# A change to a kernel

A Trainium2 kernel in raw Bass. Each change is traced through the code before it is run; then its result is given, and at the end why.

## The inputs

From the reference program:

~~~python
D_MODEL = 1024
BATCH = 1
SEQ = 256
DEPTH = 2
CHUNK = 64
N_MIXERS = 2
MIX_WIDTH = D_MODEL // 2
SGU_CHUNK = 128
SGU_HEADS = 4
SGU_HEAD_DIM = MIX_WIDTH // SGU_HEADS
CONV_WIDTH = 3
N_MEM = 256
XA_HEADS = 4
XA_HEAD_DIM = MIX_WIDTH // XA_HEADS
N_EXPERTS = 16
N_GROUPS = 4
GROUP_SIZE = N_EXPERTS // N_GROUPS
TOP_K = 2
D_EXPERT = D_MODEL // 2
N_A = (DEPTH + 1) // 2
N_B = DEPTH // 2
ALPHA = (2 * DEPTH) ** 0.25
BETA = (8 * DEPTH) ** -0.25
LN_EPS = 1e-5
H_A = 8
NOPE = 64
ROPE_D = 32
V_A = 64
Q_LORA = 256
KV_LORA = 128
W_A = H_A * V_A
H_B = 8
HD_B = 64
W_B = H_B * HD_B
H_C = 8
HD_C = 64
W_C = H_C * HD_C
DECAY_LORA = 64
AAA_LORA = 64
MV_LORA = 32
SHIFT_COLS = 3 * W_C + DECAY_LORA + AAA_LORA
ROPE_THETA = 10000.0
Q_BLOCK = 128
RWKV_DECAY_SCALE = 0.606531
GN_EPS = 64e-5
EPS = 1e-6
NEG_INF = -1e30
IN_SIZES = (Q_LORA, KV_LORA, ROPE_D, W_A,
            W_B, W_B, W_B, H_B, W_B,
            SHIFT_COLS, W_C,
            3 * D_MODEL)
IN_COLS = sum(IN_SIZES)
def setup_inputs(seed=0):
    out = dict(first_inputs(seed))
    for name, value in second_inputs(seed + 1).items():
        if name != "x":
            out[name + "_2"] = value
    return out
def setup_inputs(seed=0):
    import zlib
    import numpy as np
    out = dict(_drawn_inputs(seed))
    spreads = {}
    factors = {'sgu_ln_g': 3.352,
     'sgu_b': 2.82,
     'mla_qa_g_2': 8.0,
     'mla_kva_g_2': 8.0,
     'mla_q_g_2': 8.0,
     'mla_knope_g_2': 8.0,
     'mla_krope_g_2': 8.0,
     'fox_q_g_2': 8.0,
     'fox_k_g_2': 8.0,
     'rwkv_k_k_2': 4.502,
     'rwkv_lnx_g_2': 6.327,
     'rwkv_lnx_b_2': 6.379}
    for name, (base, spread) in spreads.items():
        noise = np.random.default_rng([zlib.crc32(name.encode()), seed]).standard_normal(out[name].shape)
        drawn = base * np.exp(spread * noise) if base else spread * noise
        out[name] = __import__('jax').numpy.asarray(drawn.astype(out[name].dtype))
    for name, factor in factors.items():
        out[name] = (out[name] * factor).astype(out[name].dtype)
    return out
~~~

## The kernel

This version passes the check below. Parts that the changes do not touch are left out, as marked.

~~~python
import concourse.bass as bass
from concourse import mybir
from contextlib import ExitStack
P = 128
T = 256
TT = T // P
D = 1024
KD = D // P
MIX = 512
KM = MIX // P
NHX = 4
XSCALE = P ** -0.5
# ... lines 13 to 22 left out
LAT = 416
CH = 64
DECAY = -0.606531
SLOT = 4096
# ... lines 27 to 29 left out
GSIGS = NG + 1
GROUP_SLOTS = (("gate", 0), ("up", 0), ("gate", 1), ("up", 1), ("down", 0), ("gate", 2), ("up", 2), ("down", 1),
# ... lines 32 to 38 stand in the diff
C_SCAN = C_CAUSAL + 3 * P
C_COS = C_SCAN + 4 * P
# ... lines 41 to 49 left out
R_SGUG, R_SGUB, R_SGUBIAS, R_RB = 0, MIX, 2 * MIX, 3 * MIX
# ... lines 51 to 53 left out
for _name, _n in (("norm", D), ("qa", 256), ("kva", 128), ("q", QK), ("kn", NOPE), ("kr", ROPE), ("fq", HC),
                  ("fk", HC), ("bf", NH), ("lg", MIX), ("lb", MIX)):
    ROWS[_name] = (NROWS, _n)
    NROWS += _n
def two_blocks(nc, x0, x0T, memT0, sguT, wfirst0, wfirst1, wmoe, wsecond, wff, lora, rw, consts, colp, rowa, lnrows, rows2, out):
# ... lines 59 to 62 left out
    MUL, ADD, SUB, MAX, MIN = ALU.mult, ALU.add, ALU.subtract, ALU.max, ALU.min
    ctx = ExitStack()
    with ctx:
# ... lines 66 to 68 left out
        def sem(name):
            if name not in semaphores:
                semaphores[name] = ctx.enter_context(nc.semaphore(name))
            return semaphores[name]
        def v3(ap, a):
            return ap.rearrange("p (a b) -> p a b", a=a)
# ... lines 75 to 82 left out
        xT = v3(wide[:, TT * D:SLOT], KD)
# ... lines 84 to 86 left out
        ARENA = 24240
        arena = sb("arena", ARENA)
        banks = [ctx.enter_context(nc.psum_tensor(f"bank{b}", [P, 512], f32)) for b in range(8)]
# ... lines 90 to 123 left out
        S_MARK = small[:, 600:604]
# ... lines 125 to 150 left out
        gates = c2(2, 4, T)
        sh = c2(13, T)
        rlT, klT, vlT = sh[:, 0:4, :], sh[:, 4:8, :], sh[:, 8:12, :]
        lora_sb = c2(1152)
        wup, vdown, vup = lora_sb[:, 0:512], v3(lora_sb[:, 512:640], 4), lora_sb[:, 640:1152]
        wff_sb = c2(KD, NH)
        oT = c2(4, T)
        vfirst = c2(4, T)
        merged = y_nat
        base2 = c2.at
        ca = Carve(base2)
        pcol = ca(2, T + 1)
        cnat = ca(TT, LAT)
        dcol = v3(arena[:, ca.at - TT * LAT:ca.at - TT * LAT + 2 * T], 2)
        cT = ca(3, T)
        PT = v3(arena[:, ca.at - 3 * T:ca.at], 2)
# ... lines 167 to 171 left out
        sq = Pm.rearrange("p a b -> p (a b)")
        sgm = v3(qTt.rearrange("p a b -> p (a b)"), TT)
        cr = Carve(base2)
        t_at = cr.at
        lw, cum, pp, pinv, pex, aa, kk, km, t1 = (cr(4, P) for _ in range(9))
        ci = Carve(t_at)
        Tm, TTm, Xm, Nl = (ci(2, 4, P) for _ in range(4))
        rk = cr(4, P)
        tw = cr(P)
        NTm, MTm, AkT, AbT = (cr(2, 4, P) for _ in range(4))
# ... lines 182 to 187 stand in the diff
        v_mid = flat2(t1)[0:32, 0:T]
        nuT = v3(arena[:, t_at + 5 * 512:t_at + 7 * 512], 4)
        vdiff = v3(arena[:, t_at:t_at + 2 * 512], 4)
        Wn, mv = flat2(Xm[:, 0, :, :]), flat2(Xm[:, 1, :, :])
        uv, yv = flat2(Nl[:, 0, :, :]), flat2(Nl[:, 1, :, :])
# ... lines 193 to 203 left out
        bank_full = [sem(f"bank_full{b}") for b in range(8)]
        bank_free = [sem(f"bank_free{b}") for b in range(8)]
        dve_step, act_step = sem("dve_step"), sem("act_step")
        class Counts:
# ... lines 208 to 210 left out
            def next(self, name):
                self.seen[name] = self.seen.get(name, 0) + 1
                return self.seen[name]
            def sends(self, s):
                first = 1 if s in bank_free else 0
                self.sent[s.name] = self.sent.get(s.name, first) + 1
                self.last, self.value = s, self.sent[s.name]
                return 1
# ... lines 219 to 225 left out
            def reuse(self, b):
                self.uses[b] += 1
                return self.uses[b]
            def used(self, b):
                return self.uses[b] + 1
# ... lines 231 to 237 left out
        def _(sp):
            n = 0
            def load(src, width):
# ... lines 241 to 244 left out
                sp.dma_start(ring[:, s * SLOT:s * SLOT + width], src).then_inc(sem(f"ring_full{s}"), 16)
# ... lines 246 to 280 left out
        def _(pool):
            pool.wait_ge(sem("memT_loaded"), 16)
            pool.dma_start(xT, x0T).then_inc(sem("xT_loaded"), 16)
# ... lines 284 to 289 left out
            for n in range(2 * DEPTH):
# ... lines 291 to 293 left out
                if n % 2 == 0:
                    with pool.Fori(0, NG) as j:
                        pool.wait_ge(sem("h_ready"), j * GS + (HSIGS * (n // 2) + 1))
                        pool.wait_ge(sem("silu_done"), j * GS + (HSIGS * (n // 2) + 1))
                        nc.gpsimd.tensor_copy(now_flat, xg_flat[:, bass.ds(j * (KD * P), KD * P)]).then_inc(sem("tokens_ready"), 1)
# ... lines 299 to 304 left out
        def _(pe_eng):
            pe = TensorCounts()
            def mark(ins, full):
                if full is not None:
                    ins.then_inc(bank_full[full], 1)
# ... lines 310 to 312 left out
            def mm(o, lhsT, rhs, start=True, stop=True, full=None, loose=False):
                mark(nc.tensor.matmul(o, lhsT, rhs, start=start, stop=stop, skip_group_check=loose), full)
            def tr(o, i, full=None):
                mark(nc.tensor.transpose(o, i, ident), full)
            def slot(width=SLOT):
                pe.close()
                n = pe.slots
                pe.slots, pe.open = n + 1, True
                pe_eng.wait_ge(sem(f"ring_full{n % RING}"), 16 * (n // RING + 1))
                return ring[:, (n % RING) * SLOT:(n % RING) * SLOT + width]
            def transpose_tokens(src, first, second):
                for g, b in enumerate((0, 5, 1, 6)):
                    tt, half = g // 2, g % 2
                    if g == 0:
                        pe_eng.wait_ge(sem(first), pe.next(first))
# ... lines 328 to 338 left out
            def proj_T(w, rhsT, bs, tiles=4):
                for m in range(tiles):
                    b = bs[m // 2]
                    if m % 2 == 0:
                        pe_eng.wait_ge(bank_free[b], pe.reuse(b))
                        bank = banks[b]
                    for k in range(KD):
                        end = k == KD - 1 and (m % 2 == 1 or m == tiles - 1)
                        mm(bank[:, (m % 2) * T:(m % 2 + 1) * T], w[:, k, m * P:(m + 1) * P], rhsT[:, k, :],
                           start=k == 0, stop=k == KD - 1, full=b if end else None)
            def proj(w, lT, bs, n=512, kt=KD, at=0):
                for tt in range(TT):
                    pe_eng.wait_ge(bank_free[bs[tt]], pe.reuse(bs[tt]))
                    bank = banks[bs[tt]]
                    for k in range(kt):
                        mm(bank[:, 0:n], lT[:, k, tt * P:(tt + 1) * P], w[:, k, at:at + n], start=k == 0, stop=k == kt - 1,
                           full=bs[tt] if k == kt - 1 else None)
            def wslot():
                return v3(slot(), KD)
# ... lines 358 to 580 left out
            def apply(vn):
                for h in range(NH):
# ... lines 583 to 587 left out
                    for t in range(3):
                        tr(bank[:, t * P:(t + 1) * P], Pm[:, h, t * P:(t + 1) * P], full=b if t == 2 else None)
                    pe_eng.wait_ge(bank_free[b], pe.used(b))
                    ob = h // 2
                    if h % 2 == 0:
                        pe_eng.wait_ge(bank_free[ob], pe.reuse(ob))
# ... lines 594 to 600 stand in the diff
                pe_eng.wait_ge(bank_free[2], pe.used(2))
                pe_eng.wait_ge(bank_free[3], pe.used(3))
                for n in range(2):
                    proj(w, oT, (n, 2 + n), kt=KM, at=n * 512)
            def merge_gates():
                for n in range(2):
                    proj(wslot(), xT, (5, 6))
            for l in range(DEPTH):
                transpose_tokens(y_nat, "h_first", "h_ready2")
                pe_eng.wait_ge(sem("lora_loaded"), 32 * (l + 1))
                proj(v3(slot(KD * LAT), KD), xT, (0, 1), n=LAT)
                pe_eng.wait_ge(bank_free[4], pe.reuse(4))
                bank = banks[4]
                for tt in range(TT):
# ... lines 615 to 620 stand in the diff
                    pe_eng.wait_ge(bank_free[b], pe.reuse(b))
                    bank = banks[b]
                    for k in range(n):
                        for tt in range(TT):
                            tr(bank[:, k * T + tt * P:k * T + (tt + 1) * P], cnat[:, tt, (at + k) * P:(at + k + 1) * P],
# ... lines 626 to 628 left out
                w = v3(slot(1536), 2)
# ... lines 630 to 637 left out
                w = slot(1024)
                for n in range(2):
                    for tt in range(TT):
                        b = 5 + (2 * n + tt) % 3
                        pe_eng.wait_ge(bank_free[b], pe.reuse(b))
                        bank = banks[b]
# ... lines 644 to 650 stand in the diff
                lf = ffn[:, 0:TT * NH]
                pe_eng.wait_ge(bank_free[4], pe.reuse(4))
# ... lines 653 to 656 left out
                proj(wslot(), xT, (0, 1))
                proj(wslot(), xT, (2, 3))
                proj(wslot(), xT, (5, 6))
                proj_T(wslot(), xT, (5, 6))
                apply(vn2[0])
                proj_T(wslot(), xT, (5, 6))
# ... lines 663 to 681 stand in the diff
                        for j in range(2):
                            mm(bank[:, j * T:(j + 1) * T], vup[0:32, (2 * g + j) * P:(2 * g + j + 1) * P], v_mid,
# ... lines 684 to 689 stand in the diff
                    for j in range(4):
                        mm(bank[:, j * P:(j + 1) * P], wup[0:64, j * P:(j + 1) * P], tw[0:64, :], full=0 if j == 3 else None)
                    pe_eng.wait_ge(bank_free[1], pe.reuse(1))
                    bank = banks[1]
                    for j in range(4):
                        mm(bank[:, j * P:(j + 1) * P], wup[64:128, j * P:(j + 1) * P], sh[64:128, 12, tok], full=1 if j == 3 else None)
                    pe_eng.wait_ge(sem("ksq_ready"), pe.next("ksq_ready"))
# ... lines 697 to 702 stand in the diff
                        for b, left, right in ((0, aa, pex), (1, pinv, pex), (2, pinv, pp), (3, aa, pp)):
                            pe_eng.wait_ge(bank_free[b], pe.reuse(b))
# ... lines 705 to 713 left out
                    for b, src in ((5, vlT[:, :, tok]), (6, pex), (7, pp), (5, cum), (3, lw)):
                        pe_eng.wait_ge(bank_free[b], pe.reuse(b))
                        bank = banks[b]
                        for j in range(4):
                            tr(bank[:, j * P:(j + 1) * P], src[:, j, :], full=b if j == 3 else None)
                    for par in range(2):
# ... lines 720 to 722 left out
                        for j in range(4):
                            tr(bank[:, j * P:(j + 1) * P], TTm[:, par, j, :], full=par if j == 3 else None)
# ... lines 725 to 800 left out
                    for h in range(NH):
                        par, j = h % 2, h // 2
                        o = hc(bank, h)
                        mm(o, AkT[:, par, j, :], hc(Vn, h), stop=False, loose=True)
                        mm(o, AbT[:, par, j, :], hc(uv, h), start=False, stop=False, loose=True)
                        for c in range(2):
                            g = 2 * tt + c
# ... lines 808 to 820 stand in the diff
                pe.close()
        @block.scalar
        def _(act_eng):
            act = Counts()
            act.shifts = 0
            def copy_out(o, b, bank_ap, func=ACT.Copy):
                act_eng.wait_ge(bank_full[b], act.next(("full", b)))
                nc.scalar.activation(o, bank_ap, func).then_inc(bank_free[b], act.sends(bank_free[b]))
            def roots(n):
                act_eng.wait_ge(sem("var_ready"), act.next("var_ready"))
                nc.scalar.activation(S_VAR[:, 0:n], S_VAR[:, 0:n], ACT.Sqrt).then_inc(sem("std_ready"), act.sends(sem("std_ready")))
            def turned_x():
                for g, b in ((1, 5), (3, 6)):
                    copy_out(xT[:, 4:8, (g // 2) * P:(g // 2 + 1) * P], b, v3(banks[b][:, :], 4))
            def two_tiles(dst, b, m, func=ACT.Copy):
                copy_out(dst[:, 2 * m:2 * m + 2, :], b, v3(banks[b][:, :], 2), func)
            for i in range(DEPTH):
# ... lines 838 to 842 left out
                if i == 0:
# ... lines 844 to 846 left out
                    act_eng.wait_ge(bank_full[5], act.next(("full", 5)))
                    nc.scalar.activation(vv[:, 1, :], banks[5][:, :], ACT.Gelu).then_inc(bank_free[5], act.sends(bank_free[5]))
                    act_eng.wait_ge(act.last, act.value)
                    nc.scalar.activation(S_MARK[:, 0:1], vv[:, 1, 0:1], ACT.Copy).then_inc(sem("gelu_done"), act.sends(sem("gelu_done")))
                    roots(2)
                else:
# ... lines 853 to 856 left out
                    act_eng.wait_ge(act.last, act.value)
                    nc.scalar.activation(S_MARK[:, 0:1], cgT[:, 3, 0:1], ACT.Copy).then_inc(sem("gelu_done"), act.sends(sem("gelu_done")))
                for h in range(NHX):
                    act_eng.wait_ge(sem("max_ready"), act.next("max_ready"))
# ... lines 861 to 875 left out
                act_eng.wait_ge(bank_full[5], act.next(("full", 5)))
                nc.scalar.activation(S_SC, banks[5][:, 0:TT * NE], ACT.Sigmoid).then_inc(bank_free[5], act.sends(bank_free[5]))
                act_eng.wait_ge(act.last, act.value)
                nc.scalar.activation(S_MARK[:, 1:2], S_SC[:, 0:1], ACT.Copy).then_inc(sem("scores_ready"), act.sends(sem("scores_ready")))
                for k, b in ((1, 5), (3, 6), (5, 7), (7, 5)):
                    copy_out(xg[:, :, k, :], b, v3(banks[b][:, :], NG))
                act_eng.wait_ge(act.last, act.value)
                nc.scalar.activation(S_MARK[:, 2:3], S_SC[:, 0:1], ACT.Silu).then_inc(sem("silu_done"), 1)
                for tt in range(TT):
                    copy_out(put[:, tt, :, :], 6 + tt, v3(banks[6 + tt][:, :], NG))
                act_eng.wait_ge(sem("spill_known"), i + 1)
                spilt = act_eng.value_load(spill_info[0:1, 0:1], min_val=0, max_val=NG)
                nc.scalar.activation(S_MARK[:, 3:4], S_SC[:, 0:1], ACT.Copy).then_inc(sem("og0_ready"), 1)
                def group_gates(kind, j, layer, sums):
                    before = j * GS + NE * layer
                    def silu(e):
                        act_eng.wait_ge(sem(kind + "gate_full"), before + (e + 1))
                        act_eng.wait_ge(sem(kind + "h_ready"), before + (layer + 1 + e))
                        nc.scalar.activation(sg, banks[5][:, :], ACT.Silu).then_inc(sem(kind + "silu_done"), 1)
                    def turned(e):
                        act_eng.wait_ge(sem(kind + "hT_full"), before + (e + 1))
                        nc.scalar.activation(hT[:, e % 2, :, :], v3(banks[6][:, :], KM), ACT.Copy).then_inc(sem(kind + "hT_ready"), 1)
# ... lines 898 to 902 left out
                    act_eng.wait_ge(sem(kind + "down_full"), j + (NG * layer + 1))
                    nc.scalar.activation(sums, banks[7][:, :], ACT.Copy).then_inc(sem(kind + "og0_ready"), 1)
# ... lines 905 to 907 left out
                with act_eng.If(spilt > 0):
                    kind = f"spill{i}_"
                    act_eng.wait_ge(sem(kind + "gathered"), 1)
                    for half in range(2):
                        nc.scalar.activation(xg_now[:, 4 * half:4 * half + 4, :], v3(banks[4 + half][:, :], 4), ACT.Copy).then_inc(sem(kind + "copied"), 1)
                    nc.scalar.activation(S_CGS, banks[6][:, 0:GS], ACT.Copy).then_inc(sem(kind + "copied"), 1)
                    nc.scalar.activation(S_MARK[:, 2:3], S_SC[:, 0:1], ACT.Silu).then_inc(sem(kind + "silu_done"), 1)
                    nc.scalar.activation(S_MARK[:, 3:4], S_SC[:, 0:1], ACT.Copy).then_inc(sem(kind + "og0_ready"), 1)
                    nc.scalar.activation(put_spill, v3(banks[7][:, 0:T], TT), ACT.Copy).then_inc(sem(kind + "tokens_ready"), 1)
                    group_gates(kind, 0, 0, og_spill[:, 0:512])
                roots(2)
            def shifted_in(n):
                for m in range(2):
                    act_shift(5 + m, 2)
            def act_shift(b, tiles):
                if act.shifts:
                    act_eng.wait_ge(sem("shift_done"), act.next("shift_done"))
                act.shifts += 1
                act_eng.wait_ge(bank_full[b], act.next(("full", b)))
                nc.scalar.activation(pcol[:, 0:tiles, 1:T + 1], v3(banks[b][:, 0:tiles * T], tiles), ACT.Copy).then_inc(bank_free[b], act.sends(bank_free[b]))
                act_eng.wait_ge(act.last, act.value)
                nc.scalar.activation(S_MARK[:, 0:1], pcol[:, tiles - 1, T:T + 1], ACT.Copy).then_inc(sem("shift_in"), act.sends(sem("shift_in")))
# ... lines 930 to 936 left out
            def softmax():
                for half in range(2):
                    act_eng.wait_ge(sem("max_ready"), act.next("max_ready"))
                    for h in range(4):
                        for tt in range(TT):
                            at = half * 8 + tt * 4 + h
                            span = Pm[:, half * 4 + h, 0:P] if tt == 0 else Pm[:, half * 4 + h, P:3 * P]
# ... lines 944 to 949 left out
            def merge_sigmoid():
                for n in range(2):
                    for tt in range(TT):
                        copy_out(sgm[:, tt, n * 512:(n + 1) * 512], 5 + tt, banks[5 + tt][:, :], ACT.Sigmoid)
                act_eng.wait_ge(act.last, act.value)
                nc.scalar.activation(S_MARK[:, 0:1], sgm[:, 1, D - 1:D], ACT.Copy).then_inc(sem("sgm_ready"), act.sends(sem("sgm_ready")))
            for l in range(DEPTH):
                roots(2)
# ... lines 958 to 963 stand in the diff
                act_eng.wait_ge(act.last, act.value)
                nc.scalar.activation(lfe, lfe, ACT.Ln, bias=1.0).then_inc(sem("gates_ln"), act.sends(sem("gates_ln")))
                for n in range(2):
                    for tt in range(TT):
                        b = 5 + (2 * n + tt) % 3
                        act_eng.wait_ge(bank_full[b], act.next(("full", b)))
                        kv = v3(banks[b][:, :], 4)
                        nc.scalar.activation(kn[:, tt, 4 * n:4 * n + 4, 0:NOPE], kv[:, :, 0:NOPE], ACT.Copy).then_inc(act_step, act.sends(act_step))
                        nc.scalar.activation(vn2[0][:, tt, 4 * n:4 * n + 4, :], kv[:, :, NOPE:P], ACT.Copy).then_inc(bank_free[b], act.sends(bank_free[b]))
# ... lines 973 to 979 stand in the diff
                for tt in range(TT):
# ... lines 981 to 984 left out
                shifted_in(2)
                act_shift(7, 1)
                turned_qk(FOXK)
                softmax()
# ... lines 989 to 995 stand in the diff
                for tt in range(TT):
                    tok = slice(tt * P, (tt + 1) * P)
                    act_eng.wait_ge(sem("shift_all"), act.next("shift_all"))
                    nc.scalar.activation(tw[0:64, :], sh[0:64, 12, tok], ACT.Tanh).then_inc(sem("tw_ready"), act.sends(sem("tw_ready")))
                    act_eng.wait_ge(sem("wa_in"), act.next("wa_in"))
                    nc.scalar.activation(flat2(lw), flat2(lw), ACT.Sigmoid).then_inc(act_step, act.sends(act_step))
                    nc.scalar.activation(flat2(aa), flat2(aa), ACT.Sigmoid).then_inc(sem("wa_ready"), act.sends(sem("wa_ready")))
                    act_eng.wait_ge(sem("ksum_ready"), act.next("ksum_ready"))
                    nc.scalar.activation(flat2(t1), flat2(t1), ACT.Sqrt).then_inc(sem("knorm_ready"), act.sends(sem("knorm_ready")))
                    act_eng.wait_ge(sem("cum_ready"), act.next("cum_ready"))
# ... lines 1006 to 1012 stand in the diff
                            copy_out(Xm[:, par, :, :], 5 + par, v3(banks[5 + par][:, :], 4))
# ... lines 1014 to 1016 left out
                merge_sigmoid()
                turned_x()
        @block.vector
        def _(dve_eng):
# ... lines 1021 to 1024 left out
            def copy_out(o, b, bank_ap):
                dve_eng.wait_ge(bank_full[b], dve.next(("full", b)))
                v.tensor_copy(o, bank_ap).then_inc(bank_free[b], dve.sends(bank_free[b]))
            def turned_x():
                for g, b in ((0, 0), (2, 1)):
                    copy_out(xT[:, 0:4, (g // 2) * P:(g // 2 + 1) * P], b, v3(banks[b][:, :], 4))
# ... lines 1031 to 1044 left out
            def layer_norm(src, dst, g, b, first, end):
# ... lines 1046 to 1049 left out
                v.scalar_tensor_tensor(dst[:, 0, :], src[:, 0, :], S_RSTD[:, 0:1], b, MUL, ADD).then_inc(sem(first), dve.sends(sem(first)))
                v.scalar_tensor_tensor(dst[:, 1, :], src[:, 1, :], S_RSTD[:, 1:2], b, MUL, ADD).then_inc(sem(end), dve.sends(sem(end)))
            def two_tiles(dst, b, m):
                copy_out(dst[:, 2 * m:2 * m + 2, :], b, v3(banks[b][:, :], 2))
            for i in range(DEPTH):
                if i:
                    turned_x()
                if i == 0:
# ... lines 1058 to 1068 left out
                    for c in range(TT):
                        dve_eng.wait_ge(bank_full[c], dve.next(("full", c)))
# ... lines 1071 to 1074 left out
                else:
# ... lines 1076 to 1078 left out
                    for m in range(2):
                        dve_eng.wait_ge(bank_full[m], dve.next(("full", m)))
# ... lines 1081 to 1109 left out
                for n in range(2):
                    for tt in range(TT):
                        b = n + 2 * tt
                        dve_eng.wait_ge(bank_full[b], dve.next(("full", b)))
# ... lines 1114 to 1130 left out
                def ranks(vals, a, dst):
# ... lines 1132 to 1142 left out
                    v.tensor_reduce(dst, v3(gt, a * GS), AX, ADD).then_inc(dve_step, dve.sends(dve_step))
# ... lines 1144 to 1148 left out
                dve_eng.wait_ge(bank_full[0], dve.next(("full", 0)))
# ... lines 1150 to 1203 left out
                for b in range(4):
                    half = slice((b % 2) * 512, (b % 2 + 1) * 512)
                    dve_eng.wait_ge(bank_full[b], dve.next(("full", b)))
                    v.scalar_tensor_tensor(y_nat[:, b // 2, half], x_nat[:, b // 2, half], ALPHA, banks[b][:, :], MUL, ADD).then_inc(bank_free[b], dve.sends(bank_free[b]))
# ... lines 1208 to 1211 left out
            def squares(src, a, n, dst):
# ... lines 1213 to 1215 left out
                v.tensor_reduce(dst, s, AX, ADD).then_inc(dve_step, dve.sends(dve_step))
# ... lines 1217 to 1227 left out
            def rope(src, dst, nh):
# ... lines 1229 to 1231 left out
                t = [v4(sq[:, k * n:(k + 1) * n], TT, nh) for k in range(4)]
# ... lines 1233 to 1239 left out
                    t = [bc(s, P, TT, NH, HALF) for s in t]
                v.tensor_tensor(dst[:, :, :, 0:HALF], t[0], t[1], SUB).then_inc(dve_step, dve.sends(dve_step))
                return v.tensor_tensor(dst[:, :, :, HALF:ROPE], t[2], t[3], ADD)
            def flat3(ap):
                return ap.rearrange("p a b c -> p (a b) c")
            def shift(l, first, tiles):
                dve_eng.wait_ge(sem("shift_in"), dve.next("shift_in"))
                v.tensor_tensor(dcol[:, 0:tiles, :], pcol[:, 0:tiles, 0:T], pcol[:, 0:tiles, 1:T + 1], SUB).then_inc(dve_step, dve.sends(dve_step))
                dve_eng.wait_ge(dve.last, dve.value)
                for m in range(tiles):
                    mu = 12 + l * CP_LAYER + first + m
                    ins = v.scalar_tensor_tensor(sh[:, first + m, :], dcol[:, m, :], col[:, mu:mu + 1], pcol[:, m, 1:T + 1], MUL, ADD)
                    if m == tiles - 1:
                        ins.then_inc(sem("shift_done"), dve.sends(sem("shift_done")))
                    else:
                        ins.then_inc(dve_step, dve.sends(dve_step))
            def turned_qk(kdim):
                for dst, g, b in ((qTt, 0, 0), (qTt, 1, 1), (kTt, 0, 2), (kTt, 1, 3)):
                    copy_out(dst[0:kdim, 4 * g:4 * g + 4, 0:P], b, v3(banks[b][0:kdim, :], 4))
            def softmax(scale):
                for half in range(2):
                    for h in range(4 * half, 4 * half + 4):
                        b = h % NDB
                        dve_eng.wait_ge(bank_full[b], dve.next(("full", b)))
                        v.scalar_tensor_tensor(Pm[:, h, :], banks[b][:, 0:3 * P], scale, cst[:, C_CAUSAL:C_CAUSAL + 3 * P], MUL, ADD).then_inc(bank_free[b], dve.sends(bank_free[b]))
                    dve_eng.wait_ge(dve.last, dve.value)
                    hs, at = slice(4 * half, 4 * half + 4), 8 * half
# ... lines 1267 to 1270 left out
            def normalise():
                for half in range(2):
                    hs, at = slice(4 * half, 4 * half + 4), 8 * half
# ... lines 1274 to 1277 left out
                    v.tensor_tensor(Pm[:, hs, P:3 * P], Pm[:, hs, P:3 * P], per_channel(S_RS[:, at + 4:at + 8], T), MUL).then_inc(sem("p_ready"), dve.sends(sem("p_ready")))
            def gated_out(g):
# ... lines 1280 to 1285 stand in the diff
                    for tt in range(TT):
                        b = n + 2 * tt
                        dve_eng.wait_ge(bank_full[b], dve.next(("full", b)))
                        half = slice(n * 512, (n + 1) * 512)
                        o = merged[:, tt, half] if first else sgm[:, tt, half]
                        v.tensor_tensor(o, banks[b][:, :], sgm[:, tt, half], MUL).then_inc(bank_free[b], dve.sends(bank_free[b]))
                dve_eng.wait_ge(dve.last, dve.value)
                if not first:
                    v.tensor_tensor(merged, merged, sgm, ADD).then_inc(dve_step, dve.sends(dve_step))
            for l in range(DEPTH):
# ... lines 1296 to 1309 left out
                for tt in range(TT):
                    copy_out(cnat[:, tt, :], tt, banks[tt][:, 0:LAT])
# ... lines 1312 to 1319 left out
                scaled(cnat[:, :, 384:LAT], S_RSTD[:, 4:6], rowv("kr"), TT, ROPE)
# ... lines 1321 to 1326 left out
                dve_eng.wait_ge(bank_full[4], dve.next(("full", 4)))
# ... lines 1328 to 1330 left out
                dve_eng.wait_ge(dve.last, dve.value)
# ... lines 1332 to 1337 stand in the diff
                dve_eng.wait_ge(sem("gates_ln"), dve.next("gates_ln"))
# ... lines 1339 to 1355 left out
                rope(qn[:, :, :, NOPE:QK], qn[:, :, :, NOPE:QK], NH).then_inc(dve_step, dve.sends(dve_step))
# ... lines 1357 to 1365 stand in the diff
                cum_sb = neg
# ... lines 1367 to 1391 left out
                for t in range(8, 12, 2):
                    shift(l, t, 2)
                shift(l, 12, 1)
                dve_eng.wait_ge(dve.last, dve.value)
                turned_qk(FOXK)
                softmax(1.0)
# ... lines 1398 to 1411 stand in the diff
                    dve_eng.wait_ge(dve.last, dve.value)
                    v.tensor_tensor(vdiff, vfirst, vlT, SUB).then_inc(sem("nu_in"), dve.sends(sem("nu_in")))
# ... lines 1414 to 1417 left out
                    v.tensor_tensor(vlT, vlT, vdiff, ADD).then_inc(dve_step, dve.sends(dve_step))
                    dve_eng.wait_ge(dve.last, dve.value)
                for tt in range(TT):
                    tok = slice(tt * P, (tt + 1) * P)
                    r_, k_, v_ = rlT[:, :, tok], klT[:, :, tok], vlT[:, :, tok]
                    v.tensor_copy(S_BIG[:, 0:1], sh[:, 12, 0:1]).then_inc(sem("shift_all"), dve.sends(sem("shift_all")))
# ... lines 1424 to 1429 stand in the diff
                    v.tensor_tensor(aa, v3(banks[1][:, :], 4), per_channel(colv(l, A0), P), ADD).then_inc(bank_free[1], dve.sends(bank_free[1]))
                    dve_eng.wait_ge(dve.last, dve.value)
                    v.tensor_copy(S_BIG[:, 0:1], sh[:, 12, 0:1]).then_inc(sem("wa_in"), dve.sends(sem("wa_in")))
                    dve_eng.wait_ge(bank_full[2], dve.next(("full", 2)))
# ... lines 1434 to 1470 left out
                    def to_end(dst, src):
                        return v.tensor_tensor(dst.rearrange("p a (c t) -> p (a c) t", c=2), src.rearrange("p a (c t) -> p (a c) t", c=2),
                                               per_channel(pcs, CH), MUL)
# ... lines 1474 to 1479 stand in the diff
                            dve_eng.wait_ge(bank_full[b], dve.next(("full", b)))
                            v.tensor_tensor(dst[:, par, :, :], v3(banks[b][:, :], 4), mat4(mask), MUL).then_inc(bank_free[b], dve.sends(bank_free[b]))
                    dve_eng.wait_ge(bank_full[4], dve.next(("full", 4)))
# ... lines 1483 to 1494 left out
                    for lev in range(1, LEVELS):
                        for par in range(2):
                            if lev < LEVELS - 1:
                                dve_eng.wait_ge(bank_full[2 * par], dve.next(("full", 2 * par)))
                                v.tensor_tensor(Tm[:, par, :, :], Tm[:, par, :, :], v3(banks[2 * par][:, :], 4), ADD).then_inc(bank_free[2 * par], dve.sends(bank_free[2 * par]))
                            dve_eng.wait_ge(bank_full[2 * par + 1], dve.next(("full", 2 * par + 1)))
# ... lines 1501 to 1507 left out
                    for c in chunks:
                        g = 2 * tt + c
                        if g:
# ... lines 1511 to 1515 left out
                            dve_eng.wait_ge(bank_full[c], dve.next(("full", c)))
# ... lines 1517 to 1521 left out
                    for c in chunks:
                        g = 2 * tt + c
                        if g:
                            dve_eng.wait_ge(bank_full[4], dve.next(("full", 4)))
                            v.tensor_tensor(states[g][0:64, :], banks[4][0:64, :], Hs[0:64, c, :], ADD).then_inc(bank_free[4], dve.sends(bank_free[4]))
                    copy_out(yv, 4, banks[4][:, :])
                    dve_eng.wait_ge(dve.last, dve.value)
                    y3, q3 = v3(yv, NH), v3(ysq, NH)
# ... lines 1530 to 1535 left out
                    v.tensor_tensor(ysq, yv, yv, MUL).then_inc(dve_step, dve.sends(dve_step))
# ... lines 1537 to 1543 left out
                    v.tensor_tensor(yv, yv, rowv("lg"), MUL).then_inc(dve_step, dve.sends(dve_step))
                    dve_eng.wait_ge(dve.last, dve.value)
                    v.tensor_tensor(q3, v3(Vn, NH), per_channel(S_RS[:, 0:NH], HC), MUL).then_inc(dve_step, dve.sends(dve_step))
# ... lines 1547 to 1554 stand in the diff
                turned_x()
                for n in range(2):
                    for tt in range(TT):
                        b = n + 2 * tt
                        dve_eng.wait_ge(bank_full[b], dve.next(("full", b)))
                        half = slice(n * 512, (n + 1) * 512)
                        v.tensor_tensor(x_nat[:, tt, half], x_nat[:, tt, half], banks[b][:, :], ADD).then_inc(bank_free[b], dve.sends(bank_free[b]))
# ... lines 1562 to 1583 left out
    for at, f in ((C_COS, np.cos), (C_SIN, np.sin)):
# ... lines 1585 to 1592 left out
def kernel(**inputs):
# ... lines 1594 to 1598 left out
    def tiles(w):
        k, n = w.shape
        return w.reshape(k // P, P, n).transpose(1, 0, 2).reshape(P, -1)
    def cut(w, edges):
        return [tiles(w[:, lo:hi]) for lo, hi in zip(edges[:-1], edges[1:])]
    def chan(w):
        return w.reshape(-1, P).T
    def cat(parts):
        return np.ascontiguousarray(np.concatenate(parts, axis=1))
    halves, half3, half4 = (0, 512, 1024), (0, 512, 1024, 1536), (0, 512, 1024, 1536, 2048)
    w_kv, w_in = [cut(w, halves) for w in a["w_kv"]], [cut(a["w_in_a"][0], half3), cut(a["w_in_b"][0], half4)]
    w_o = [cut(w, halves) for w in a["w_out"]]
    first = [cat(w_kv[0] + w_in[0] + w_kv[1][0:1] + w_o[0] + w_kv[1][1:2]), cat(w_in[1] + w_o[1])]
    moe = np.empty((DEPTH, NG, GS * PER_EXPERT, P, SLOT), np.float32)
    for s, (name, e) in enumerate(GROUP_SLOTS):
        w = a["w_" + name][:, e::GS]
        moe[:, :, s] = w.reshape(DEPTH, NG, -1, P, w.shape[-1]).transpose(0, 1, 3, 2, 4).reshape(DEPTH, NG, P, SLOT)
    at = np.cumsum([0, LAT, MIX, MIX, MIX, MIX, NH, MIX, MIX, MIX, MIX, 128, MIX])
    c_lat, c_ga, c_fq, c_fk, c_fv, c_ff, c_gb, c_r, c_k, c_v, c_wa, c_gc, c_mg = at
    second, ff, lora, cols, rows2 = [], [], [], [], []
    colp = [a["conv_w"][0].reshape(3, 4, P).transpose(2, 1, 0).reshape(P, 12)]
    for l in range(DEPTH):
# ... lines 1621 to 1630 stand in the diff
        lo = np.zeros((P, 1152), np.float32)
        lo[0:64, 0:512], lo[64:128, 0:512] = a["rwkv_w_up_2"][l], a["rwkv_a_up_2"][l]
        lo[:, 512:640] = tiles(a["rwkv_v_down_2"][0])
# ... lines 1634 to 1640 left out
    arrays = {
        "x0": tokens.reshape(TT, P, D).transpose(1, 0, 2), "x0T": tokens.T.reshape(KD, P, T).transpose(1, 0, 2),
        "memT0": a["mem"][0].T.reshape(KD, P, T).transpose(1, 0, 2), "sguT": a["sgu_w"][0].transpose(2, 0, 1),
        "wfirst0": first[0], "wfirst1": first[1], "wmoe": moe, "wsecond": np.stack(second), "wff": np.stack(ff),
        "lora": np.stack(lora), "rw": tiles(a["router_w"]).reshape(P, KD, NE), "consts": constants(), "colp": np.concatenate(colp, axis=1),
# ... lines 1646 to 1657 left out
~~~

## The check

Each version is built for the chip and then run in the instruction-level simulator with its race detector on. The run must end, and the outputs must be finite and agree with the reference within bounds. A version can fail by a data race, a semaphore race, a deadlock, NaN or inf, wrong values, a read of memory that it has not written, or a refusal by the build. The simulator fills memory that was never written with NaN and refuses most reads of bytes that still belong to an earlier tile.

## Change 1, to the kernel above

~~~diff
--- before.py
+++ after.py
@@ -32,7 +32,8 @@
                ("gate", 3), ("up", 3), ("down", 2), ("down", 3))
 NDB = 5
 LOADS_FIRST = [[SLOT] * 9, [SLOT] * 6]
-LOADS_SECOND = ([KD * LAT, SLOT, 1536, 1024, SLOT, SLOT, SLOT, SLOT, SLOT, SLOT, SLOT, KD * P] + [SLOT] * 12)
+LOADS_SECOND = ([KD * LAT, SLOT, SLOT, 1536, 1024, SLOT, SLOT, SLOT, SLOT, SLOT, SLOT, KD * P] + [SLOT] * 4 +
+                [SLOT // 2, SLOT] * 2 + [SLOT] * 5)
 C_ID, C_STRICT, C_INCL, C_BLOCK, C_TRI, C_ONES, C_LEV = [P * n for n in range(7)]
 LEVELS = 6
 C_CAUSAL = C_LEV + LEVELS * P
@@ -182,6 +183,8 @@
         Vn, Kn, Rn, Bn, Kp = (cr(MIX) for _ in range(5))
         Hs = cr(2, MIX)
         states = [cr(MIX) for _ in range(3)]
+        oT_c = cr(4, T)
+        sgm_half = v3(arena[:, cr.at - 1024 - 3 * MIX - 2 * MIX - 4 * MIX:cr.at - 1024 - 3 * MIX - 2 * MIX - 2 * MIX], TT)
         pcs, pc0 = cr(8), cr(16)
         def flat2(ap):
             return ap.rearrange("p a b -> p (a b)")
@@ -594,7 +597,7 @@
                     o = banks[ob][HC * (h % 2):HC * (h % 2) + HC, :]
                     mm(o[:, 0:T], vn[:, 0, h, :], PT[:, h % 2, 0:T], stop=False, loose=True)
                     mm(o[:, P:T], vn[:, 1, h, :], PT[:, h % 2, T:T + P], start=False, full=ob if h % 2 else None, loose=True)
-            def merge_values():
+            def merge_values(oT):
                 w = v3(slot(), KM)
                 pe_eng.wait_ge(bank_free[0], pe.used(0))
                 pe_eng.wait_ge(bank_free[1], pe.used(1))
@@ -615,6 +618,7 @@
                     for k in range(KD):
                         mm(bank[:, tt * NH:(tt + 1) * NH], xT[:, k, tt * P:(tt + 1) * P], wff_sb[:, k, :],
                            start=k == 0, stop=k == KD - 1, full=4 if tt and k == KD - 1 else None)
+                proj_T(wslot(), xT, (5, 6))
                 proj_T(wslot(), xT, (5, 6))
                 pe_eng.wait_ge(sem("lat_ready"), pe.next("lat_ready"))
                 for b, at, n in ((2, 0, 2), (3, 2, 1)):
@@ -644,7 +648,6 @@
                         mm(bank[:, 0:256], cT[:, 2, tt * P:(tt + 1) * P], w[:, n * 512:n * 512 + 256])
                         mm(bank[:, 256:512], cT[:, 2, tt * P:(tt + 1) * P], w[:, n * 512 + 256:(n + 1) * 512], full=b)
                 proj_T(wslot(), xT, (5, 6))
-                proj_T(wslot(), xT, (5, 6))
                 turn_qk(QK)
                 scores(QK)
                 pe_eng.wait_ge(sem("logf_ready"), pe.next("logf_ready"))
@@ -663,19 +666,30 @@
                 proj_T(v3(slot(KD * P), KD), xT, (7,), tiles=1)
                 turn_qk(FOXK)
                 scores(FOXK)
-                merge_values()
+                merge_values(oT)
                 merge_gates()
                 apply(vn2[1])
                 proj_T(wslot(), xT, (5, 6))
-                merge_values()
-                merge_gates()
+                def values_b(n):
+                    w = v3(slot(SLOT // 2), KM)
+                    pe_eng.wait_ge(bank_free[0], pe.used(0))
+                    pe_eng.wait_ge(bank_free[1], pe.used(1))
+                    pe_eng.wait_ge(bank_free[2], pe.used(2))
+                    pe_eng.wait_ge(bank_free[3], pe.used(3))
+                    proj(w, oT, (3, 4), kt=KM)
+                def turn_y():
+                    pe_eng.wait_ge(sem("y_ready"), pe.next("y_ready"))
+                    pe_eng.wait_ge(bank_free[0], pe.reuse(0))
+                    for j in range(4):
+                        tr(banks[0][:, j * P:(j + 1) * P], yv[:, j * P:(j + 1) * P], full=0 if j == 3 else None)
+                values_b(0)
                 pe_eng.wait_ge(sem("shift_ready"), pe.next("shift_ready"))
                 if l:
-                    pe_eng.wait_ge(bank_free[4], pe.reuse(4))
-                    bank = banks[4]
+                    pe_eng.wait_ge(bank_free[2], pe.reuse(2))
+                    bank = banks[2]
                     for k in range(4):
-                        mm(bank[0:32, 0:T], vdown[:, k, :], vlT[:, k, :], start=k == 0, stop=k == 3, full=4 if k == 3 else None)
-                    pe_eng.wait_ge(bank_free[4], pe.used(4))
+                        mm(bank[0:32, 0:T], vdown[:, k, :], vlT[:, k, :], start=k == 0, stop=k == 3, full=2 if k == 3 else None)
+                    pe_eng.wait_ge(bank_free[2], pe.used(2))
                     for g in range(2):
                         pe_eng.wait_ge(bank_free[g], pe.reuse(g))
                         bank = banks[g]
@@ -684,6 +698,9 @@
                                full=g if j else None)
                 for tt in range(TT):
                     tok = slice(tt * P, (tt + 1) * P)
+                    if tt:
+                        values_b(1)
+                        turn_y()
                     pe_eng.wait_ge(sem("tw_ready"), pe.next("tw_ready"))
                     pe_eng.wait_ge(bank_free[0], pe.reuse(0))
                     bank = banks[0]
@@ -697,6 +714,7 @@
                     pe_eng.wait_ge(bank_free[2], pe.reuse(2))
                     bank = banks[2]
                     mm(bank[:, :], mat(C_BLOCK), flat2(t1), full=2)
+                    proj(wslot(), xT, (5, 6))
                     pe_eng.wait_ge(sem("rows_ready"), pe.next("rows_ready"))
                     for par in range(2):
                         hs = slice(64 * par, 64 * par + 64)
@@ -808,13 +826,9 @@
                             if g:
                                 mm(o[64 * c:64 * c + 64, :], QT[0:64, par, j, c * CH:(c + 1) * CH], hc(states[g - 1][0:64, :], h),
                                    start=False, full=4 if h == NH - 1 and c else None, loose=True)
-                    pe_eng.wait_ge(sem("y_ready"), pe.next("y_ready"))
-                    pe_eng.wait_ge(bank_free[0], pe.reuse(0))
-                    bank = banks[0]
-                    for j in range(4):
-                        tr(bank[:, j * P:(j + 1) * P], yv[:, j * P:(j + 1) * P], full=0 if j == 3 else None)
-                merge_values()
                 merge_gates()
+                turn_y()
+                merge_values(oT_c)
                 transpose_tokens(merged, "merged_ready", "merged_ready")
                 for n in range(2):
                     proj(wslot(), xT, (n, 2 + n))
@@ -958,6 +972,7 @@
                 turned_x()
                 silu_gate(0)
                 roots(6)
+                shifted_in(0)
                 act_eng.wait_ge(sem("gates_neg"), act.next("gates_neg"))
                 lfe = ffn[:, TT * NH:2 * TT * NH]
                 nc.scalar.activation(lfe, lfe, ACT.Exp).then_inc(act_step, act.sends(act_step))
@@ -973,7 +988,6 @@
                 act_eng.wait_ge(act.last, act.value)
                 nc.scalar.activation(S_MARK[:, 0:1], vn2[0][:, 1, 7, 0:1], ACT.Copy).then_inc(sem("kv_ready"), act.sends(sem("kv_ready")))
                 roots(32)
-                shifted_in(0)
                 shifted_in(1)
                 turned_qk(QK)
                 softmax()
@@ -989,7 +1003,6 @@
                 merge_sigmoid()
                 turned_p()
                 silu_gate(0)
-                merge_sigmoid()
                 if l:
                     act_eng.wait_ge(sem("nu_in"), act.next("nu_in"))
                     nc.scalar.activation(nuT, nuT, ACT.Sigmoid).then_inc(sem("nu_ready"), act.sends(sem("nu_ready")))
@@ -1006,7 +1019,13 @@
                     nc.scalar.activation(flat2(pp), flat2(cum), ACT.Exp).then_inc(act_step, act.sends(act_step))
                     nc.scalar.activation(flat2(pinv), flat2(cum), ACT.Exp, scale=-1.0).then_inc(act_step, act.sends(act_step))
                     nc.scalar.activation(flat2(pex), flat2(pex), ACT.Exp).then_inc(sem("decay_ready"), act.sends(sem("decay_ready")))
-                    for b, dst in ((5, Vn), (6, Kn), (7, Rn), (5, Bn)):
+                    for half in range(TT):
+                        copy_out(sgm_half[:, half, :], 5 + half, banks[5 + half][:, :], ACT.Sigmoid)
+                    act_eng.wait_ge(act.last, act.value)
+                    nc.scalar.activation(S_MARK[:, 0:1], sgm_half[:, 1, 0:1], ACT.Copy).then_inc(sem("sgm_ready"), act.sends(sem("sgm_ready")))
+                    copy_out(Vn, 5, banks[5][:, :])
+                    act_eng.wait_ge(sem("half_merged"), act.next("half_merged"))
+                    for b, dst in ((6, Kn), (7, Rn), (5, Bn)):
                         copy_out(dst, b, banks[b][:, :])
                     for lev in range(1, LEVELS):
                         for par in range(2):
@@ -1280,6 +1299,18 @@
                 for j in range(4):
                     dve_eng.wait_ge(bank_full[j], dve.next(("full", j)))
                     v.tensor_tensor(oT[:, j, :], banks[j][:, 0:T], gates[:, g, j, :], MUL).then_inc(bank_free[j], dve.sends(bank_free[j]))
+            def merge_half(n):
+                half = slice(n * 512, (n + 1) * 512)
+                dve_eng.wait_ge(sem("sgm_ready"), dve.next("sgm_ready"))
+                for tt, b in ((0, 3), (1, 4)):
+                    dve_eng.wait_ge(bank_full[b], dve.next(("full", b)))
+                    v.tensor_tensor(sgm_half[:, tt, :], banks[b][:, :], sgm_half[:, tt, :], MUL).then_inc(bank_free[b], dve.sends(bank_free[b]))
+                dve_eng.wait_ge(dve.last, dve.value)
+                v.tensor_tensor(merged[:, :, half], merged[:, :, half], sgm_half, ADD).then_inc(sem("half_merged"), dve.sends(sem("half_merged")))
+            def gated_y(tt):
+                tok = slice(tt * P, (tt + 1) * P)
+                dve_eng.wait_ge(bank_full[0], dve.next(("full", 0)))
+                v.tensor_tensor(oT_c[:, :, tok], v3(banks[0][:, :], 4), gates[:, 0, :, tok], MUL).then_inc(bank_free[0], dve.sends(bank_free[0]))
             def merge(first):
                 dve_eng.wait_ge(sem("sgm_ready"), dve.next("sgm_ready"))
                 for n in range(2):
@@ -1332,6 +1363,10 @@
                 v.tensor_tensor(lfe, lf, neg, MIN).then_inc(sem("gates_neg"), dve.sends(sem("gates_neg")))
                 v.tensor_scalar(lf, lf, 0.0, None, MIN).then_inc(dve_step, dve.sends(dve_step))
                 dve_eng.wait_ge(dve.last, dve.value)
+                v.memset(pcol[:, :, 0:1], 0.0).then_inc(dve_step, dve.sends(dve_step))
+                dve_eng.wait_ge(dve.last, dve.value)
+                for t in range(0, 4, 2):
+                    shift(l, t, 2)
                 copy_out(cT[:, 0:2, :], 2, v3(banks[2][:, :], 2))
                 copy_out(cT[:, 2, :], 3, banks[3][:, 0:T])
                 dve_eng.wait_ge(dve.last, dve.value)
@@ -1357,9 +1392,7 @@
                 dve_eng.wait_ge(dve.last, dve.value)
                 krope = rope(cnat[:, :, 384:LAT].unsqueeze(2), kn[:, :, :, NOPE:QK], 1)
                 krope.then_inc(sem("qk_ready"), dve.sends(sem("qk_ready")))
-                v.memset(pcol[:, :, 0:1], 0.0).then_inc(dve_step, dve.sends(dve_step))
-                dve_eng.wait_ge(dve.last, dve.value)
-                for t in range(0, 8, 2):
+                for t in range(4, 8, 2):
                     shift(l, t, 2)
                 turned_qk(QK)
                 softmax(QK ** -0.5)
@@ -1398,14 +1431,13 @@
                 merge(True)
                 normalise()
                 gated_out(1)
-                merge(False)
                 dve_eng.wait_ge(dve.last, dve.value)
                 v.tensor_copy(S_BIG[:, 0:1], sh[:, 12, 0:1]).then_inc(sem("shift_ready"), dve.sends(sem("shift_ready")))
                 if l == 0:
                     v.tensor_copy(vfirst, vlT).then_inc(dve_step, dve.sends(dve_step))
                     dve_eng.wait_ge(dve.last, dve.value)
                 else:
-                    copy_out(v_mid, 4, banks[4][0:32, 0:T])
+                    copy_out(v_mid, 2, banks[2][0:32, 0:T])
                     for g in range(2):
                         dve_eng.wait_ge(bank_full[g], dve.next(("full", g)))
                         v.tensor_tensor(nuT[:, 2 * g:2 * g + 2, :], v3(banks[g][:, :], 2), per_channel(colv(l, V0)[:, 2 * g:2 * g + 2], T), ADD).then_inc(bank_free[g], dve.sends(bank_free[g]))
@@ -1424,6 +1456,8 @@
                     v.tensor_tensor(kk, k_, per_channel(colv(l, KK), P), MUL).then_inc(dve_step, dve.sends(dve_step))
                     dve_eng.wait_ge(dve.last, dve.value)
                     v.tensor_tensor(t1, kk, kk, MUL).then_inc(sem("ksq_ready"), dve.sends(sem("ksq_ready")))
+                    if tt:
+                        gated_y(0)
                     dve_eng.wait_ge(bank_full[0], dve.next(("full", 0)))
                     v.tensor_tensor(lw, v3(banks[0][:, :], 4), per_channel(colv(l, W0), P), ADD).then_inc(bank_free[0], dve.sends(bank_free[0]))
                     dve_eng.wait_ge(bank_full[1], dve.next(("full", 1)))
@@ -1474,6 +1508,7 @@
                     to_end(cum, aa).then_inc(dve_step, dve.sends(dve_step))
                     to_end(lw, pinv).then_inc(dve_step, dve.sends(dve_step))
                     v.tensor_tensor(pp, pp, r_, MUL).then_inc(sem("rows_ready"), dve.sends(sem("rows_ready")))
+                    merge_half(tt)
                     for par in range(2):
                         copy_out(NTm[:, par, :, :], 0, v3(banks[0][:, :], 4))
                         for b, dst, mask in ((1, MTm, C_STRICT), (2, AkT, C_INCL), (3, AbT, C_INCL)):
@@ -1547,8 +1582,7 @@
                     v.tensor_tensor(yv, yv, rowv("lb"), ADD).then_inc(dve_step, dve.sends(dve_step))
                     dve_eng.wait_ge(dve.last, dve.value)
                     v.tensor_tensor(yv, yv, ysq, ADD).then_inc(sem("y_ready"), dve.sends(sem("y_ready")))
-                    dve_eng.wait_ge(bank_full[0], dve.next(("full", 0)))
-                    v.tensor_tensor(oT[:, :, tok], v3(banks[0][:, :], 4), gates[:, 0, :, tok], MUL).then_inc(bank_free[0], dve.sends(bank_free[0]))
+                gated_y(1)
                 merge(False)
                 dve_eng.wait_ge(dve.last, dve.value)
                 v.tensor_copy(S_BIG[:, 0:1], merged[:, 1, D - 1:D]).then_inc(sem("merged_ready"), dve.sends(sem("merged_ready")))
@@ -1621,10 +1655,11 @@
         w = a["w_in_2"][l]
         def c(lo, n=MIX):
             return tiles(w[:, lo:lo + n])
-        parts = [c(c_lat, LAT), c(c_ga), tiles(a["mla_w_uq_2"][l]), tiles(a["mla_w_ukv_2"][l]), c(c_r), c(c_k), c(c_fq), c(c_fk),
+        parts = [c(c_lat, LAT), c(c_ga), c(c_r), tiles(a["mla_w_uq_2"][l]), tiles(a["mla_w_ukv_2"][l]), c(c_k), c(c_fq), c(c_fk),
                  c(c_fv), c(c_gb), c(c_v), c(c_wa, P)]
-        parts += [tiles(a["w_pa_2"][l]), c(c_mg), c(c_mg + 512), c(c_gc), tiles(a["w_pb_2"][l]), c(c_mg + 1024), c(c_mg + 1536),
-                  tiles(a["w_pc_2"][l]), c(c_mg + 2048), c(c_mg + 2560)] + cut(a["w_out_2"][l], halves)
+        parts += [tiles(a["w_pa_2"][l]), c(c_mg), c(c_mg + 512), c(c_gc)]
+        pb = cut(a["w_pb_2"][l], halves)
+        parts += [pb[0], c(c_mg + 1024), pb[1], c(c_mg + 1536), c(c_mg + 2048), c(c_mg + 2560), tiles(a["w_pc_2"][l])] + cut(a["w_out_2"][l], halves)
         assert [p.shape[1] for p in parts] == LOADS_SECOND
         second.append(cat(parts))
         ff.append(c(c_ff, NH).reshape(P, KD, NH))
~~~

### Trace

1. The hunks in diff order.
 - Loads: LOADS_SECOND reordered, with two half slots for w_pb.
 - Carve: `oT_c = cr(4, T)` added after `states`; `sgm_half` is a window ending 7 MIX below `oT_c`'s start.
 - PE: `merge_values(oT)` takes an argument; the `c_r` projection moves ahead of the `lat_ready` wait; `values_b` uses banks 3 and 4; `turn_y` uses bank 0; `v_mid`'s product moves from bank 4 to 2; a gate projection into 5 and 6 joins each `tt`; `merge_gates` now precedes the last `turn_y`.
 - ACT: `shifted_in(0)` moves up after `roots(6)`; one `merge_sigmoid` goes; sigmoid into `sgm_half`, with `sgm_ready` and `half_merged`.
 - DVE: `merge_half` and `gated_y` added; the `pcol` memset and shifts 0 to 3 move ahead of the `cT` copies; `merge(False)` for the second branch goes; `v_mid` is copied from bank 2; `gated_y(0)` runs in trip 1 and `gated_y(1)` after the loop.
 - Host: `parts` reordered, w_pb cut in halves.

2. Do slots match loads? PE takes: latent, ga, r, 1536 (uq), 1024 (ukv), k, fq, fk, fv, gb, v, 1024 (wa); then pa, two gates, gc; pb0, gate 1024, pb1, gate 1536; gates 2048 and 2560, pc, two w_out. That is 12 + 4 + 4 + 5 = 25, and the host list has the same order and widths. `values_b` views 2048 columns as 4 x 512, which is `tiles` of a 512 x 512 half. The SP loop is left out; the order agrees.

3. Space. From the printed carves, `c2` holds 2048 + 3328 + 1152 + 64 + 1024 + 1024 = 8640 words if it starts at 0. `cr` reaches 4608 (nine of 512), 5120, 5248, 9344, 11904 (five MIX), 12928 (`Hs`), 14464 (`states`), 15488 (`oT_c`), 15512. The sum is 24152 words, 96608 bytes, against 24240 words, 96960 bytes. It fits on the printed carves; lines 125 to 150 and 193 to 203 are left out.

4. Which bytes is `sgm_half`? Offset 14464 - 1536 - 1024 - 2048 = 9856 to 10880, exactly `Kn` and `Rn`. ACT copies `Vn` (9344 to 9856) first, and writes `Kn` and `Rn` only after `act_eng.wait_ge(sem("half_merged"), ...)`. In trip 1 ACT's sigmoid waits for bank 5 from a PE projection issued after trip 0's readers of `Kn` and `Rn`; the Trainium skill's page on TensorE says matmuls start and complete in program order.

5. Can the banks lock? `values_b(0)` fills 3 and 4; PE's scan reuse of 3 waits for `merge_half`, which DVE reaches right after `rows_ready`. It needs `sgm_ready`, which needs banks 5 and 6, filled before PE waits on `rows_ready`. No cycle. Banks 0 to 4 are freed by DVE and 5 to 7 by ACT in the new lines, so the per-engine counts of `next(("full", b))` stay consistent.

6. Does `turn_y` read a live `yv` in trip 1? `yv` is `Nl[:, 1]`, offset 3584 to 4096, which is also `km`. Before `gated_y(0)`, DVE in trip 1 writes only `kk` (3072 to 3584) and `t1` (4096 to 4608) there. `gated_y(0)` waits for bank 0 after the transposes, so `km` is written later. Safe.

7. Does the early `merge_sigmoid` hit `yv` in the last trip? `sgm` is `qTt`, whose offset stands in lines 167 to 171, left out. Undecided, and the verdict does not use it.

8. Next the moved shifts. `shift` writes `dcol[:, 0:tiles, :]`. `cnat = ca(TT, LAT)` is followed at once by `dcol = v3(arena[:, ca.at - TT * LAT:ca.at - TT * LAT + 2 * T], 2)`, so `dcol` starts where `cnat` starts: 512 of its 832 words. That covers all 416 columns of token tile 0 and columns 0 to 95 of token tile 1. Is `cnat` dead when the moved shifts run?

9. PE's reader: after the two projections it waits on `lat_ready`, then runs `tr(bank[:, k * T + tt * P:...], cnat[:, tt, (at + k) * P:(at + k + 1) * P], ...)` into banks 2 and 3. With `(2, 0, 2), (3, 2, 1)` that is columns 0 to 383 of both token tiles. DVE learns that these reads ended only from `bank_full[2]` and `bank_full[3]`, awaited in `copy_out(cT[:, 0:2, :], 2, ...)` and `copy_out(cT[:, 2, :], 3, ...)`.

10. In the new code `for t in range(0, 4, 2): shift(l, t, 2)` stands before both copies. Could `shift_in` close the gap? ACT sends it after `bank_full[5]` or `bank_full[6]`, which come from `proj_T(wslot(), xT, (5, 6))` for `c_r`. PE issues that projection before it waits on `lat_ready` and transposes. Completion of the projection therefore says nothing about the later transposes. The second trip, t = 2, waits for bank 6 of the same projection. DVE's other earlier waits, bank 4 and `dve.last`, also precede the transposes or concern DVE alone. Nothing orders the `dcol` write against PE's reads of `cnat`. The Trainium skill's overview says unsynced concurrent access to the same memory is a real hazard between engines.

11. In the version before, the shifts followed the `cT` copies and `krope`, so both readers were finished. There is now a second consequence: `krope = rope(cnat[:, :, 384:LAT].unsqueeze(2), ...)` still runs after them. Columns 384 to 415 of token tile 0 are flat words 384 to 415, inside `dcol`'s 512, at `dcol[:, 1, 128:160]`. DVE has overwritten the normalised rope key of tokens 0 to 127 with shift differences, on every schedule, in both layers. `mla` scores for those keys are finite but wrong.

12. Remaining places. The `pcol` memset touches column 0 while ACT writes columns 1 to 256: disjoint. ACT's second `act_shift` waits on `shift_done` before it reaches `gates_neg`; DVE's shifts 0 to 3 wait for `shift_in`, and DVE awaits ACT's `gates_ln` after them, so no lock. `v_mid` in bank 2: `reuse(2)`, then `used(2)` after DVE's copy, consistent. `merge_values(oT_c)` waits on `bank_free[0]`, which `gated_y(1)` increments last.

13. Weighing. Two faults share one cause, `dcol` lying on `cnat`. The missing order between DVE's shift and PE's transposes is present on every schedule, starts in layer 0, and is met by the race detector during the run. The lost rope key is also certain, but it shows only when outputs are compared. The expected first failure is the data race on `cnat`, with wrong values behind it.

Verdict before the run: it fails with a data race (chance of passing: 3 in 100).

### Result

The version failed with a data race.

~~~text
RaceCondition: Single-core race (core 0)
READ(arena) without proper synchronization with prior op WRITE(arena) which is DVE instruction #313, but this READ is only synchronized with DVE instructions through #307.
Prior Instruction I-7222 : DVE TensorTensor wait:S[shift_in]>=1 out=[dt.float32@arena_set+9154:[[24240, 128], [1, 512]]] in=[dt.float32@arena_set+8640:[[24240, 128], [257, 2], [1, 256]], dt.float32@arena_set+8641:[[24240, 128], [257, 2], [1, 256]]] op=AluOpType.subtract  update:S[dve_step]++1
Current Instruction I-2351 :  PE Matmult wait:S[bank_free2]>=11 out=[dt.float32@bank2_set:[[512, 128], [1, 128]]] in=[dt.float32@cst_set:[[2800, 128], [1, 128]], dt.float32@arena_set+9154:[[24240, 128], [1, 128]]] start_tensor_calc=True stop_tensor_calc=True is_transpose=True tile_size=(128, 128) tile_position=(0, 0) 
~~~

## Trying a fix

Steps 8 to 11 found this fault. DVE #313, I-7222, writes `dcol` at 9154 = 8640 + 514, where `cnat` starts; PE's I-2351 transposes those words, synchronized only through #307. Shifts 0 to 3 need a buffer outside `cnat`; `oT` is idle until `gated_out(0)`.

~~~diff
--- before.py
+++ after.py
@@ -1264,9 +1264,10 @@
             def shift(l, first, tiles):
                 dve_eng.wait_ge(sem("shift_in"), dve.next("shift_in"))
-                v.tensor_tensor(dcol[:, 0:tiles, :], pcol[:, 0:tiles, 0:T], pcol[:, 0:tiles, 1:T + 1], SUB).then_inc(dve_step, dve.sends(dve_step))
+                diff = oT if first < 4 else dcol
+                v.tensor_tensor(diff[:, 0:tiles, :], pcol[:, 0:tiles, 0:T], pcol[:, 0:tiles, 1:T + 1], SUB).then_inc(dve_step, dve.sends(dve_step))
                 dve_eng.wait_ge(dve.last, dve.value)
                 for m in range(tiles):
                     mu = 12 + l * CP_LAYER + first + m
-                    ins = v.scalar_tensor_tensor(sh[:, first + m, :], dcol[:, m, :], col[:, mu:mu + 1], pcol[:, m, 1:T + 1], MUL, ADD)
+                    ins = v.scalar_tensor_tensor(sh[:, first + m, :], diff[:, m, :], col[:, mu:mu + 1], pcol[:, m, 1:T + 1], MUL, ADD)
                     if m == tiles - 1:
                         ins.then_inc(sem("shift_done"), dve.sends(sem("shift_done")))
~~~

The early differences now lie in `oT`, so both PE's transposes and `krope` find `cnat` intact. In layer 1, `values_b(1)` has read `oT` before the projection behind `shift_in`. Later shifts keep `dcol`, as `oT` is then live. No count or space total changes. The main risks are an alias of `oT` in left-out lines and the early final `merge_sigmoid` writing `sgm`, whose place is unprinted. Chance of passing: 77 in 100.

The patched version passed the check.

The run confirms that the race on `cnat` is gone and that no later fault stops the simulator; the patched version was not run on a chip. The patch cures the fault: the early differences leave `cnat`, with no wait added, and the early projection, shifts and their overlap stay. The try's reason for the later shifts is too wide. Shifts 4 to 7 still precede `softmax(QK ** -0.5)`, and so come before `gated_out(0)` makes `oT` live. They can keep `dcol` because they follow `krope` and the `cT` copies, and only shifts 8 to 12 can meet a live `oT`. That `oT` is idle until `gated_out(0)` rests partly on left-out lines. The pass bears it out for the simulator only.

## Why change 1 failed

The rule, from the Trainium skill's overview, is that unsynchronised concurrent access to one memory is a real hazard between engines. Before the change the shifts followed the `cT` copies, whose `bank_full` waits cover the transposes, and `krope`. A chip would be harmed too (not run): by the code, `krope` would also read overwritten words.

The trace in hindsight. The verdict before the run was right. Steps 8 to 10 decided it and hold: `dcol` on `cnat`, and `shift_in` from a projection issued before the transposes. The result confirms that the `c2` carve starts at 0, as step 3 assumed, since `pcol` stands at 8640.

Recounted: 25 slots, 24152 of 24240 words, `sgm_half` at offsets 9856 to 10880, 96 columns of token tile 1, words 384 to 415.

Step 11's overwritten rope key was not reached by the failing run; the patch removes it too, since the early differences leave `cnat`. Step 3 rested partly on lines left out, as did step 4's claim about the readers of `Kn` and `Rn`. Step 7 left `sgm` open; the patched version passing shows no fault there in the simulator.

To carry over. When a block is moved earlier, look up the scratch it writes: if that is a window carved over another buffer, list that buffer's remaining readers on every engine and find what orders each before the moved write.
